# Hybrid layer: attention and state-space scan over 576 tokens, output projection

A Trainium2 kernel in Tile, and a series of changes to it. Each change is traced through the code, then its result is given.

The input projection runs in blocks of 128 features: `dense` accumulates 16 k-steps per half of the 576 columns in one bank, with weights and activations each split into two F32R parts by `split_next` and `prep`. All other work (norms, attention tasks, convolutions, `scan_task`, gating, mixing) is written as Python generators that `Schedule.tick` resumes between the k-steps, so a `yield n` sets where a task's instructions are traced among the matmuls and the other tasks. Tiles come from hand-kept lists: 28 `slots`, 8 `rslots`, 8 PSUM `banks` and 12 `tiny`. Data order comes from the traced order, from which the framework derives the semaphores, and from Python flags such as `ready["R"]`, `grp.bc`, `grp.h` and `grp.done`. The output projection then sums an attention half and an SSM half into the `part` tiles.

## The inputs

The reference program's inputs, by name, type and shape:

~~~text
x_prompt: float32 [1, 512, 2048]
x_sample: float32 [8, 8, 2048]
cache_k: float32 [1, 8, 128, 4, 64]
cache_v: float32 [1, 8, 128, 4, 64]
state_conv: float32 [1, 8, 3, 3072]
state_ssm: float32 [1, 8, 32, 64, 128]
norm_pre: float32 [1, 2048]
w_in: float32 [1, 2048, 9760]
attn_sink: float32 [1, 32]
attn_norm: float32 [1, 2048]
conv_w: float32 [1, 4, 3072]
conv_b: float32 [1, 3072]
dt_bias: float32 [1, 32]
a_log: float32 [1, 32]
d_skip: float32 [1, 32]
ssm_norm: float32 [1, 2048]
w_out: float32 [1, 4096, 2048]
norm_post: float32 [1, 2048]
~~~

## The kernel

This version passes the check below. Parts that the changes do not touch are left out, as marked.

~~~python
from contextlib import ExitStack
import numpy as np
import concourse.bass as bass
import concourse.tile as tile
from concourse import mybir
from concourse._compat import with_exitstack
F32 = mybir.dt.float32
F32R = mybir.dt.float32r
AF = mybir.ActivationFunctionType
ALU = mybir.AluOpType
PSUM = bass.MemoryType.PSUM
DRAM = bass.MemoryType.DRAM
P = 128
T = 576
TP = 512
TS = 64
D = 2048
KB = 16
EPS = 1e-6
NEG = -1e30
SPLITS = ((0, 288), (288, 288))
_Q, _K, _V, _G, _Z, _X, _DT = 0, 2048, 2304, 2560, 4608, 6656, 9728
def _pair_cols(base, j):
    a = 16 * (j // 8) + j % 8
    return np.r_[base + 64 * a: base + 64 * a + 64, base + 64 * (a + 8): base + 64 * (a + 8) + 64]
def _block_order():
    cols, names = [], []
    def add(name, c):
        names.append(name)
        cols.append(c)
    def xbc(g):
        add(("B", g), np.arange(_X + 2048 + 128 * g, _X + 2048 + 128 * g + 128))
        add(("C", g), np.arange(_X + 2560 + 128 * g, _X + 2560 + 128 * g + 128))
        for i in range(4):
            add(("x", g, i), np.arange(_X + 512 * g + 128 * i, _X + 512 * g + 128 * i + 128))
    def zb(g):
        for i in range(4):
            add(("z", g, i), np.arange(_Z + 512 * g + 128 * i, _Z + 512 * g + 128 * i + 128))
# ... lines 39 to 50 left out
NAMES, COLS = _block_order()
NBLK = len(NAMES)
def xbc_col(name):
    if name[0] == "x":
        return 4 * name[1] + name[2]
    return (16 if name[0] == "B" else 20) + name[1]
class Schedule:
    def __init__(self):
        self.t = 0
        self.tasks = []
    def spawn(self, gen, delay=0):
        self.tasks.append([self.t + delay, gen])
    def tick(self):
        self.t += 1
        for task in list(self.tasks):
            while task[0] <= self.t:
                try:
                    task[0] = self.t + next(task[1])
                except StopIteration:
                    self.tasks.remove(task)
                    break
    def until(self, cond):
        n = 0
        while not cond():
            self.tick()
            n += 1
            assert n < 5000, "stuck"
    def drain(self):
        self.until(lambda: not self.tasks)
class Slots:
    def __init__(self, sch, tiles):
        self.sch, self.free, self.n = sch, list(tiles), len(tiles)
        self.low = self.n
        self.names = {t.name for t in tiles}
    def _pop(self):
        self.low = min(self.low, len(self.free) - 1)
        return self.free.pop(0)
    def get(self, keep=0):
        while len(self.free) <= keep:
            yield 1
        return self._pop()
    def take(self, keep=0):
        self.sch.until(lambda: len(self.free) > keep)
        return self._pop()
    def put(self, *tiles):
        for t in tiles:
            assert t.name in self.names and not any(t.name == f.name for f in self.free), t.name
            self.free.append(t)
class Banks(Slots):
    held = 0
    def get(self):
        while len(self.free) <= max(0, 2 - self.held):
            yield 1
        return self._pop()
    def dense(self):
        self.held += 1
        return self.take()
    def done(self, *tiles):
        self.held -= len(tiles)
        self.put(*tiles)
def wait(cond):
    while not cond():
        yield 1
@with_exitstack
def kern(ctx: ExitStack, tc: tile.TileContext, a: dict, o: dict):
    nc = tc.nc
    V, S, G, PE = nc.vector, nc.scalar, nc.gpsimd, nc.tensor
    dma = nc.sync.dma_start
    ctx.enter_context(tc.manual_schedule())
    def pool(name, bufs=1, **kw):
        return ctx.enter_context(tc.tile_pool(name=name, bufs=bufs, **kw))
# ... lines 122 to 124 left out
    def sb(name, shape, dtype=F32):
        return cst.tile(shape, dtype, name=name, tag=name)
    def const(name, shape):
        t = sb("c_" + name, shape)
        dma(t, a[name])
        return t
    sch = Schedule()
    NS, NR, NW = 28, 8, 3
    W_ = 604
    slots = Slots(sch, [sb(f"s{i}", [P, W_]) for i in range(NS)])
    rslots = Slots(sch, [sb(f"r{i}", [P, 512], F32R) for i in range(NR)])
    banks = Banks(sch, [psp.tile([P, 512], F32, name=f"bank{i}", tag=f"bank{i}") for i in range(8)])
    tiny = Slots(sch, [sb(f"t{i}", [P, 8]) for i in range(12)])
    raw = [sb(f"raw{i}", [P, 1024]) for i in range(3)]
    wH = [sb(f"wH{i}", [P, 1024], F32R) for i in range(NW)]
    wL = [sb(f"wL{i}", [P, 1024], F32R) for i in range(NW)]
    X = [sb(f"x{i}", [P, 2, T], F32R) for i in range(KB)]
    m_d = [dr.tile([P, T], F32, name=f"m_d{j}", tag=f"m_d{j}") for j in range(32)]
    aT_d = dr.tile([32, T], F32, name="aT_d", tag="aT_d")
    eT_d = dr.tile([32, T], F32, name="eT_d", tag="eT_d")
    order = [a["win"][i, c] for i in range(NBLK) for c in range(2)]
    order += [a["wout"][c, h, k] for h in range(2) for c in range(KB) for k in range(2)]
    loaded, split = [0], [0]
    def load_next():
        s = loaded[0]
        if s < len(order):
            dma(raw[s % 3], order[s])
            loaded[0] += 1
    def split_next():
        s = split[0]
        if s < len(order):
            assert s < loaded[0]
            if s == len(order) - 1:
                for q in range(2):
                    src = raw[s % 3][:, 512 * q:512 * q + 512]
                    S.copy(wlast[q], src)
                    V.tensor_tensor(wlast[2 + q], src, wlast[q].bitcast(F32), ALU.subtract)
            else:
                S.copy(wH[s % NW], raw[s % 3])
                (G if s % 4 == 1 and s > 4 else V).tensor_tensor(wL[s % NW], raw[s % 3], wH[s % NW].bitcast(F32), ALU.subtract)
            split[0] += 1
            load_next()
    wlast = []
    def w_piece(s, k):
        c = slice(128 * k, 128 * k + 128)
        if s == len(order) - 1:
            c = slice(128 * (k % 4), 128 * (k % 4) + 128)
            return wlast[k // 4][:, c], wlast[2 + k // 4][:, c]
        return wH[s % NW][:, c], wL[s % NW][:, c]
    def mm3(out, h, l, x, t0, n, start, stop):
        PE.matmul(out, h, x[:, 0, t0:t0 + n], start=start, stop=False)
        PE.matmul(out, h, x[:, 1, t0:t0 + n], start=False, stop=False)
        PE.matmul(out, l, x[:, 0, t0:t0 + n], start=False, stop=stop)
    nblk = [0]
    ready = {"dt": False, "R": False}
    xfree = [0]
    def unit(i, pt, part, kb):
        s = 2 * i + kb // 8
        assert s < split[0]
        t0, n = SPLITS[part]
        h, l = w_piece(s, kb % 8)
        mm3(pt[:, :n], h, l, X[kb], t0, n, kb == 0, kb == KB - 1)
    def dense(evac, before=None, both=False, last=False, release=True):
        i = nblk[0]
        nblk[0] += 1
        if both:
            pts = [banks.dense(), banks.dense()]
            for kb in range(KB):
                if before:
                    before(kb)
                for part in range(2):
                    sch.tick()
                    unit(i, pts[part], part, kb)
                if kb == 2 or kb == 9:
                    split_next()
            for part in range(2):
                t0, n = SPLITS[part]
                evac(pts[part], t0, n)
            if release:
                banks.done(*pts)
            return
        for part in range(2):
            pt = banks.dense()
            for kb in range(KB):
                sch.tick()
                unit(i, pt, part, kb)
                if (part, kb) in ((0, 6), (1, 9)):
                    split_next()
                if last and part:
                    xfree[0] = kb + 1
            t0, n = SPLITS[part]
            evac(pt, t0, n)
            banks.done(pt)
    def evac_mul(dst):
        def f(pt, t0, n):
            sch.until(lambda: ready["R"])
            V.tensor_tensor(dst[:, t0:t0 + n], pt[:, :n], R[:, t0:t0 + n], ALU.mult)
        return f
    def pieces(t0, n):
        return [(t, min(P, t0 + n - t)) for t in range(t0, t0 + n, P)]
    def inv_rms(acc, nfeat, r, t0=0, nt=T):
        pt = yield from banks.get()
        pc = pieces(t0, nt)
        for c, (t, n) in enumerate(pc):
            PE.matmul(pt[:n, c:c + 1], acc[:, t:t + n], ones[:, 0:1], start=True, stop=True)
        yield 1
        tv = yield from tiny.get()
        tt = yield from tiny.get()
        k = len(pc)
        v, t, r = tv[:, :k], tt[:, :k], r[:, :k]
        V.memset(v, 1.0)
        m = pc[-1][1]
        V.tensor_scalar(v[:, 0:k - 1], pt[:, 0:k - 1], 1.0 / nfeat, EPS, op0=ALU.mult, op1=ALU.add)
        V.tensor_scalar(v[:m, k - 1:k], pt[:m, k - 1:k], 1.0 / nfeat, EPS, op0=ALU.mult, op1=ALU.add)
        banks.put(pt)
        yield 1
        S.activation(r, v, AF.Sqrt)
        yield 3
        V.reciprocal(r, r)
        V.tensor_tensor(t, r, r, ALU.mult)
        V.scalar_tensor_tensor(t, t, -0.5, v, op0=ALU.mult, op1=ALU.mult)
        V.scalar_tensor_tensor(r, t, 1.5, r, op0=ALU.add, op1=ALU.mult)
        tiny.put(tv, tt)
        yield 4
    def spread(r, out, t0=0, nt=T):
        pc = pieces(t0, nt)
        for g in (pc[:4], pc[4:]):
            if not g:
                continue
            pa = yield from banks.get()
            s0, w = g[0][0], sum(n for _, n in g)
            for t, n in g:
                c = (t - t0) // P
                PE.matmul(pa[:, t - s0:t - s0 + n], r[:n, c:c + 1].broadcast_to([n, P]), ident[:n, :n], start=True, stop=True)
            yield 1
            if w > 64:
                S.copy(out[:, s0:s0 + w], pa[:, :w])
            else:
                V.tensor_copy(out[:, s0:s0 + w], pa[:, :w])
            banks.put(pa)
        yield 2
    xr = []
    def load_x(kb):
        t = slots.take()
        dma(t[:, :T], a["xT"][:, kb])
        xr.append(t)
    gpre = const("gpre", [P, KB])
    load_x(0)
    wd = slots.take()
    dma(wd[:, :512], a["wdt"])
    load_next()
    for kb in range(1, 6):
        load_x(kb)
    load_next()
    for kb in range(6, KB):
        load_x(kb)
        if kb == 12:
            load_next()
    ident = const("ident", [P, P])
    ones = sb("ones", [P, P])
    G.memset(ones, 1.0)
    R = sb("R", [P, T])
    wdt = [rslots.take(), rslots.take()]
    wdr = [t.rearrange("p (k c) -> p k c", k=8) for t in wdt]
    pdt = [banks.take(), banks.take()]
    def prep(kb):
        x = xr[kb][:, :T]
        S.activation(X[kb][:, 0], x, AF.Copy, scale=gpre[:, kb:kb + 1])
        V.scalar_tensor_tensor(X[kb][:, 1], x, gpre[:, kb:kb + 1], X[kb][:, 0].bitcast(F32), op0=ALU.mult, op1=ALU.subtract)
        if kb % 2:
            G.tensor_tensor(x, x, x, ALU.mult)
    def before(kb):
        if kb == 0:
            prep(0)
            for q in range(2):
                src = wd[:, 256 * q:256 * q + 256].rearrange("p (k c) -> p k c", k=8)
                S.copy(wdr[q][:, :, 0:32], src)
                V.tensor_tensor(wdr[q][:, :, 32:64], src, wdr[q][:, :, 0:32].bitcast(F32), ALU.subtract)
            split_next()
            prep(1)
            slots.put(wd)
        if kb + 2 < KB:
            prep(kb + 2)
        if kb == 3:
            split_next()
        for part, (t0, n) in enumerate(SPLITS):
            w = wdr[kb // 8][:, kb % 8]
            PE.matmul(pdt[part][:64, :n], w, X[kb][:, 0, t0:t0 + n], start=kb == 0, stop=False)
            PE.matmul(pdt[part][:64, :n], w, X[kb][:, 1, t0:t0 + n], start=False, stop=kb == KB - 1)
    def rms_x():
        for kb in range(0, KB, 2):
            S.activation(xr[kb][:, :T], xr[kb][:, :T], AF.Square)
            yield 1
        for kb in range(2, KB, 2):
            V.tensor_tensor(xr[0][:, :T], xr[0][:, :T], xr[kb][:, :T], ALU.add)
            if kb < 10:
                G.tensor_tensor(xr[1][:, :T], xr[1][:, :T], xr[kb + 1][:, :T], ALU.add)
            else:
                V.tensor_tensor(xr[0][:, :T], xr[0][:, :T], xr[kb + 1][:, :T], ALU.add)
            yield 2
        V.tensor_tensor(xr[0][:, :T], xr[0][:, :T], xr[1][:, :T], ALU.add)
        slots.put(*xr[1:])
        r = yield from tiny.get()
        yield 2
        yield from inv_rms(xr[0], D, r)
        slots.put(xr[0])
        yield from spread(r, R)
        tiny.put(r)
        V.tensor_tensor(kn0[:, :T], kn0[:, :T], R, ALU.mult)
        V.tensor_tensor(vn0[:, :T], vn0[:, :T], R, ALU.mult)
        ready["R"] = True
    def evac_raw(dst):
        def f(pt, t0, n):
            S.copy(dst[:, t0:t0 + n], pt[:, :n])
        return f
    kn0 = slots.take()
    assert NAMES[0] == ("k", 0) and NAMES[1] == ("v", 0)
    dense(evac_raw(kn0), before=before, both=True)
    vn0 = slots.take()
    dtr = slots.take()
    h = TP - 288
    S.copy(dtr[:64, :288], pdt[0][:64, :288])
    S.copy(dtr[:64, 288:T], pdt[1][:64, :288])
    banks.put(*pdt)
    rslots.put(*wdt)
    sch.spawn(rms_x())
    dense(evac_raw(vn0))
    W5 = [P, 5, 32]
    tri = const("tri", [P, P])
    stri = const("stri", [P, P])
    btri = const("btri", [TS, TS])
    bstri = const("bstri", [TS, TS])
    bsel2 = const("bsel2", [P, 8])
    ii64 = const("ii64", [64, 32])
    dt_ = sb("dt", W5)
    a_tok = sb("a_tok", W5)
    de = sb("de", W5)
    dch = sb("dch", [P, 12, 32])
    dskip = const("dskip", [P, KB])
    cw = const("convwb", [P, 24, 5])
    tails = sb("tails", [P, 24, 9, 3])
    dma(tails[:, :, 1:9], a["stconv"])
    def dt_task():
        dtb = yield from slots.get()
        yield from wait(lambda: ready["R"])
        V.tensor_tensor(dtr[:64, :T], dtr[:64, :T], R[:64], ALU.mult)
        yield 2
        An = dtb[:, 32:64]
        dma(dtb[:, 0:32], a["dtb"])
        dma(An, a["alog"])
        V.tensor_scalar(cw, cw, 0.5, None, op0=ALU.mult)
        pd = yield from banks.get()
        for c in range(5):
            n = min(P, T - P * c)
            PE.matmul(pd[:n, 32 * c:32 * c + 32], dtr[:64, P * c:P * c + n], ii64, start=True, stop=True)
        slots.put(dtr)
        yield 4
        S.activation(An, An, AF.Exp)
        big = yield from slots.get()
        big2 = yield from slots.get()
        xd, u, s_ = (big[:, 160 * k:160 * k + 160].rearrange("p (c h) -> p c h", c=5) for k in range(3))
        s2, q_, dA = (big2[:, 160 * k:160 * k + 160].rearrange("p (c h) -> p c h", c=5) for k in range(3))
        V.memset(xd[:, 4], 0.0)
# ... lines 388 to 394 left out
        yield 3
        V.tensor_scalar(s_, u, 2.0, None, op0=ALU.add)
        V.reciprocal(s_, s_)
        V.tensor_tensor(s_, u, s_, ALU.mult)
        V.tensor_tensor(s2, s_, s_, ALU.mult)
        V.tensor_scalar(q_, s2, 1.0 / 19, None, op0=ALU.mult)
        yield 4
        for k in range(8, 0, -1):
# ... lines 403 to 405 left out
        V.scalar_tensor_tensor(q_, q_, 1.0, s_, op0=ALU.add, op1=ALU.mult)
        V.tensor_scalar(xd, xd, 0.0, None, op0=ALU.max)
        V.scalar_tensor_tensor(dt_, q_, 2.0, xd, op0=ALU.mult, op1=ALU.add)
        V.scalar_tensor_tensor(dA, dt_, -1.0, An.unsqueeze(1).broadcast_to(W5), op0=ALU.mult, op1=ALU.mult)
# ... lines 410 to 413 left out
        for c in range(5):
            n = P if c < 4 else TS
            t1, t2 = (tri, stri) if c < 4 else (btri, bstri)
            hs = slice(32 * c, 32 * c + 32)
            PE.matmul(pA[:n, hs], t1, dA[:n, c], start=True, stop=True)
            PE.matmul(pB[:n, hs], t2, dA[:n, c], start=True, stop=True)
            o_, f_ = (pC, P * c) if c < 4 else (pA, 256)
            PE.matmul(o_[:32, f_:f_ + n], dA[:n, c], t1, start=True, stop=True)
        yield 1
        for sl, c0, c1 in ((slice(0, P), 0, 4), (slice(0, TS), 4, 5)):
            V.tensor_copy(a_tok[sl, c0:c1], pA[sl, 32 * c0:32 * c1].rearrange("p (c h) -> p c h", h=32))
            S.activation(de[sl, c0:c1], pB[sl, 32 * c0:32 * c1].rearrange("p (c h) -> p c h", h=32), AF.Exp)
        aT, eT = dtb[:, :T], big[:, :T]
# ... lines 427 to 454 left out
    class Sums:
        def __init__(self):
            self.acc, self.seen = None, {}
        def add(self, src, c0, n):
            if self.acc is None:
                self.acc = yield from slots.get()
            yield 1
            first = not self.seen.get(c0)
            self.seen[c0] = True
            if first:
                S.activation(self.acc[:, c0:c0 + n], src, AF.Square)
            else:
                sq = yield from slots.get()
                S.activation(sq[:, :n], src, AF.Square)
                yield 3
                G.tensor_tensor(self.acc[:, c0:c0 + n], self.acc[:, c0:c0 + n], sq[:, :n], ALU.add)
                slots.put(sq)
        def finish(self, nfeat, r):
            yield wait_sums[0]
            yield from inv_rms(self.acc[:, :T], nfeat, r)
            slots.put(self.acc)
    vts = sb("vts", [P, 2, P])
    class Pair:
        def __init__(self, pr):
            self.pr, self.kready, self.vready = pr, False, False
            self.q, self.sg, self.nq, self.npv = {}, {}, 0, 0
    class Block:
        def __init__(self):
            self.po, self.asked, self.nq, self.nv = None, False, 0, 0
    sumA = Sums()
    attn_done = [0]
    def k_task(st):
        kn = st.kn
        yield from wait(lambda: ready["R"])
        st.kHH = []
        for hf in range(2):
# ... lines 491 to 496 left out
            G.memset(st.kL[hf][64 - 64 * hf:128 - 64 * hf].bitcast(F32), 0.0)
        yield 3
        for hf in range(2):
            r0 = slice(64 * hf, 64 * hf + 64)
            V.tensor_tensor(st.kL[hf][r0], kn[r0, :TP], st.kHH[hf][r0].bitcast(F32), ALU.subtract)
        dma(o["kp"][:, st.pr], kn[:, TP - P:TP])
        dma(o["ks"][st.pr, :, :, 0:120], a["ckT"][st.pr, :, :, 8:P])
        dma(o["ks"][st.pr, :, :, 120:P], kn[:, TP:T].rearrange("p (b t) -> p b t", b=8))
        yield 2
        st.kready = True
    def v_task(st, vn):
        yield from wait(lambda: ready["R"])
        pa = yield from banks.get()
        pb = yield from banks.get()
        st.vt = yield from slots.get()
        for c in range(4):
            PE.transpose(pa[:, P * c:P * c + P], vn[:, P * c:P * c + P], ident)
        PE.transpose(pb[:TS, :P], vn[:, TP:T], ident)
        dma(o["vp"][:, st.pr], vn[:, TP - P:TP])
        yield 1
        S.copy(st.vt[:, :512], pa)
        V.tensor_copy(vts[:TS, st.pr], pb[:TS, :P])
        banks.put(pa, pb)
        slots.put(vn)
        dma(o["vs"][st.pr, 0:120], a["cv"][st.pr, 8:P])
        for b in range(8):
            dma(o["vs"][st.pr, 120:P, b], vts[8 * b:8 * b + 8, st.pr])
        yield 2
        st.vready = True
    def q_task(st, jj, qn):
        qA = yield from rslots.get()
        qB = yield from rslots.get()
        S.copy(qA[0:64], qn[0:64, :TP])
        S.copy(qB[64:128], qn[64:128, :TP])
        G.tensor_copy(st.qs[:, :512].rearrange("p (b j t) -> p b j t", b=8, j=8)[:, :, jj], qn[:, TP:T].rearrange("p (b t) -> p b t", b=8))
        yield 3
        V.tensor_tensor(qA[64:128], qn[0:64, :TP], qA[0:64].bitcast(F32), ALU.subtract)
        V.tensor_tensor(qB[0:64], qn[64:128, :TP], qB[64:128].bitcast(F32), ALU.subtract)
        slots.put(qn)
        yield 6
        st.q[jj] = (qA, qB)
    def g_task(st, jj, gh):
        sg = yield from slots.get()
        S.activation(sg[:, :T], gh[:, :T], AF.Tanh, scale=0.5)
        yield 3
        V.scalar_tensor_tensor(sg[:, :T], sg[:, :T], 1.0, gh[:, :T], op0=ALU.add, op1=ALU.mult)
        slots.put(gh)
        yield 2
        G.tensor_copy(st.sgs[:, TS * jj:TS * jj + TS], sg[:, TP:T])
        st.sg[jj] = sg
    def qb_task(st, jj, qb, u):
        j = 8 * st.pr + jj
        yield from wait(lambda: st.kready and st.vready and jj in st.q)
        qA, qB = st.q[jj]
        n = 256 if qb else 128
        c0 = 256 - n
        k0 = 128 * (qb + 1) - n
        qc = slice(128 * qb, 128 * qb + 128)
        if u.po is None and not u.asked:
            u.asked = True
            u.po = yield from banks.get()
        yield from wait(lambda: u.po is not None)
        sc = yield from banks.get()
        for hf, qt in ((0, qA), (1, qB)):
            out = sc[:, 256 * hf + c0:256 * hf + 256]
            PE.matmul(out, qt[:, qc], st.kHH[hf][:, k0:k0 + n], start=True, stop=False)
            PE.matmul(out, qt[:, qc], st.kL[hf][:, k0:k0 + n], start=False, stop=True)
        u.nq += 1
        if u.nq == 4:
# ... lines 566 to 574 left out
        for hf in range(2):
            V.tensor_tensor_reduce(p_[:, hf, c0:], sc[:, 256 * hf + c0:256 * hf + 256], mask2[:, c0:],
                                   1.0, -3e38, ALU.add, ALU.max, mx[:, hf:hf + 1])
        banks.put(sc)
        V.scalar_tensor_tensor(nm, mx, -0.125, nsinkb[:, 2 * j:2 * j + 2], op0=ALU.mult, op1=ALU.min)
        V.tensor_tensor(es, nm, sinkb[:, 2 * j:2 * j + 2], ALU.add)
        yield 3
        for hf in range(2):
            S.activation(p_[:, hf, c0:], p_[:, hf, c0:], AF.Exp, bias=nm[:, hf:hf + 1], scale=0.125,
                         accum_out=den[:, hf:hf + 1])
        S.activation(es, es, AF.Exp)
        yield 4
        V.tensor_tensor(den, den, es, ALU.add)
        V.reciprocal(den, den)
        for hf in range(2):
            V.tensor_scalar(p_[:, hf, c0:], p_[:, hf, c0:], den[:, hf:hf + 1], None, op0=ALU.mult)
        tiny.put(tn)
        yield 6
        pt = yield from banks.get()
        nk = n // 128
        for hf in range(2):
            for k in range(nk):
                PE.transpose(pt[:, 128 * (hf * nk + k):128 * (hf * nk + k) + 128],
                             p_[:, hf, c0 + 128 * k:c0 + 128 * k + 128], ident)
        yield 1
        pT = yield from slots.get()
        slots.put(pslot)
        S.copy(pT[:, :256 * nk], pt[:, :256 * nk])
        banks.put(pt)
        yield 6
# ... lines 605 to 611 left out
    def o_task(st, jj, u):
        j = 8 * st.pr + jj
        yield from wait(lambda: u.nv == 4 and jj in st.sg)
        yield 1
        sg = st.sg[jj]
# ... lines 617 to 626 left out
    def smp_task(st):
        pr = st.pr
        own, ck, cv = [], [], []
        for h in range(2):
            for src, dst in (("ckT", ck), ("cv", cv)):
# ... lines 632 to 634 left out
                dma(dst[h], a[src][pr, :, 4 * h:4 * h + 4])
        yield from wait(lambda: len(st.q) == 8 and st.kready and st.vready)
        osb = yield from banks.get()
        done = []
        def one(b):
            sc = yield from banks.get()
# ... lines 641 to 682 left out
        for b in range(8):
            sch.spawn(one(b))
            yield 8
        yield from wait(lambda: len(done) == 8 and len(st.sg) == 8)
        yield 2
        ms = yield from slots.get()
# ... lines 689 to 698 left out
        attn_done[0] += 1
    def next_block(name, evac, **kw):
        assert NAMES[nblk[0]] == name, (NAMES[nblk[0]], name)
        dense(evac, **kw)
# ... lines 703 to 729 left out
    def attn_end():
        yield from wait(lambda: attn_done[0] == 18)
        yield from sumA.finish(4 * D, rs[0])
        ready["attn"] = True
    sch.spawn(attn_end())
    class Group:
        def __init__(self, g):
            self.g, self.x, self.nx, self.hs = g, [], 0, {}
            self.bc, self.h, self.nc = {}, {}, 0
            self.done = set()
            self.y = {}
    def conv_task(grp, name, U, k):
# ... lines 742 to 744 left out
        y = yield from slots.get()
        S.activation(y[:, :600], U[:, 0:600], AF.Identity, scale=cw[:, k, 0:1], bias=cw[:, k, 4:5])
        yield 3
        for w in range(1, 4):
            V.scalar_tensor_tensor(y[:, :600], U[:, w:w + 600], cw[:, k, w:w + 1], y[:, :600], op0=ALU.mult, op1=ALU.add)
            yield 2
        S.activation(U[:, :600], y[:, :600], AF.Tanh)
# ... lines 752 to 754 left out
        def smp(t):
            return t[:, 515:603].rearrange("p (b w) -> p b w", w=11)[:, :, 0:8]
# ... lines 757 to 760 left out
        yield 2
        grp.bc[name[0] if name[0] != "x" else name[2]] = dst
    def conv_block(grp, name):
        k = xbc_col(name)
        U = slots.take()
# ... lines 766 to 768 left out
        def f(pt, t0, n):
            m = min(t0 + n, TP) - t0
            V.tensor_tensor(U[:, 3 + t0:3 + t0 + m], pt[:, :m], R[:, t0:t0 + m], ALU.mult)
            if m < n:
                V.tensor_tensor(Us[:, :, 3:11], pt[:, m:n].rearrange("p (b w) -> p b w", w=8),
                                R[:, TP:].rearrange("p (b w) -> p b w", w=8), ALU.mult)
        next_block(name, f)
        sch.spawn(conv_task(grp, name, U, k), 1)
    def scan_task(grp, c):
        g = grp.g
        n, c0 = (P, P * c) if c < 4 else (TS, TP)
        cs = slice(c0, c0 + n)
        h8 = slice(8 * g, 8 * g + 8)
        yield from wait(lambda: ready["dt"] and len(grp.bc) == 6 and (c < 2 or c - 2 in grp.done))
        B, C = grp.bc["B"], grp.bc["C"]
        Xg = [grp.bc[i] for i in range(4)]
        Ms = [(yield from slots.get()), (yield from slots.get())]
        Mv = [m[:, :512].rearrange("p (h l) -> p h l", h=4) for m in Ms]
        for q in range(2):
            dma(Mv[q][:n, :, :n], bass.AP(tensor=aT_d.tensor, offset=aT_d.offset + (8 * g + 4 * q) * T + c0,
                                          ap=[[0, n], [T, 4], [1, n]]))
        Es = yield from slots.get()
        E = Es[:, :512].rearrange("p (i l) -> p i l", i=4)
        for hf in range(2):
            dma(E[64 * hf:64 * hf + 64, :, :n],
                bass.AP(tensor=eT_d.tensor, offset=eT_d.offset + (8 * g + hf) * T + c0, ap=[[0, 64], [2 * T, 4], [1, n]]))
        px = yield from banks.get()
        pb = yield from banks.get()
        for i in range(4):
            PE.transpose(px[:n, P * i:P * i + P], Xg[i][:, cs], ident)
        PE.transpose(pb[:n, 0:P], B[:, cs], ident)
        PE.matmul(pb[:n, P:P + n], B[:, cs], C[:, cs], start=True, stop=True)
        yield 2
        xs_ = yield from slots.get()
        xes = yield from slots.get()
        sms = yield from slots.get()
        xdt = xs_[:, :512].rearrange("p (h d) -> p h d", h=8)
        xde = xes[:, :512].rearrange("p (h d) -> p h d", h=8)
        Bt, cbm = sms[:, 0:P], sms[:, P:2 * P]
        V.tensor_tensor(xdt[:n], px[:n].rearrange("p (h d) -> p h d", h=8),
                        dt_[:n, c, h8].unsqueeze(2).broadcast_to([n, 8, 64]), ALU.mult)
        banks.put(px)
        V.tensor_tensor(cbm[:n, :n], pb[:n, P:P + n], (tri if c < 4 else btri)[:n, :n], ALU.mult)
        S.copy(Bt[:n], pb[:n, 0:P])
        banks.put(pb)
        yield 2
        G.tensor_tensor(xde[:n], xdt[:n], de[:n, c, h8].unsqueeze(2).broadcast_to([n, 8, 64]), ALU.mult)
        for q in range(2):
            for h in range(4):
                k = 8 * g + 4 * q + h
                G.tensor_scalar(Mv[q][:n, h, :n], Mv[q][:n, h, :n], a_tok[:n, c, k:k + 1], 0.0, op0=ALU.subtract, op1=ALU.min)
            yield 3
            S.activation(Mv[q][:n, :, :n], Mv[q][:n, :, :n], AF.Exp)
        for q in range(2):
            yield 2
            V.tensor_tensor(Mv[q][:n, :, :n], Mv[q][:n, :, :n], cbm[:n, :n].unsqueeze(1).broadcast_to([n, 4, n]), ALU.mult)
        yield 6
        py = yield from banks.get()
        pyv = py.rearrange("p (i l) -> p i l", i=4)[:, :, :n]
        for i in range(4):
            for hf in range(2):
                h = 2 * i + hf
                PE.matmul(py[64 * hf:64 * hf + 64, P * i:P * i + n], xdt[:n, h], Mv[h // 4][:n, h % 4, :n],
                          start=True, stop=True)
        slots.put(*Ms, xs_)
        if c < 4:
            if c:
                yield from wait(lambda: c - 1 in grp.h)
                hprev = grp.h[c - 1]
                pi = yield from banks.get()
# ... lines 839 to 847 left out
            if c:
                V.tensor_tensor(hn[:, :512], hn[:, :512], pS, ALU.add)
            else:
                S.copy(hn[:, :512], pS)
            banks.put(pS)
# ... lines 853 to 860 left out
            if c:
# ... lines 862 to 864 left out
                yadd = E
            else:
                yadd = pyv
        else:
            yield from sample(grp, n, cs, C, Bt, xes, E)
            slots.put(xes, sms)
            V.tensor_tensor(E[:, :, :TS], E[:, :, :TS], pyv, ALU.add)
            yadd = E
        for i in range(4):
            k = 4 * g + i
            V.scalar_tensor_tensor(Xg[i][:, cs], Xg[i][:, cs], dskip[:, k:k + 1], yadd[:, i, :n], op0=ALU.mult, op1=ALU.add)
        banks.put(py)
        slots.put(Es)
# ... lines 878 to 881 left out
    def sample(grp, n, cs, C, Bt, xes, E):
# ... lines 883 to 885 left out
        BR = yield from rslots.get()
        BH, BL = BR[:, 0:P], BR[:, P:2 * P]
# ... lines 888 to 925 left out
        for w in range(2):
            for b in range(4 * w, 4 * w + 4):
                sch.spawn(seq(b))
                yield 6
            yield from wait(lambda: cnt[w] == 4)
            yield 2
            yi = yield from slots.get()
# ... lines 933 to 942 left out
            banks.put(pq)
        yield from wait(lambda: len(fin) == 8)
        rslots.put(Xs, BR)
    def z_task(grp, i, zh, sums):
# ... lines 947 to 950 left out
        slots.put(zh)
        yield from wait(lambda: len(grp.done) == 5)
        yield 2
        x = grp.bc[i]
        G.tensor_tensor(th[:, :T], th[:, :T], x[:, :T], ALU.mult)
        slots.put(x)
# ... lines 957 to 959 left out
    def z_end(grp, sums):
        yield from wait(lambda: len(grp.y) == 4)
        g = grp.g
        yield from sums.finish(4 * 512, rs[1 + g])
# ... lines 964 to 970 left out
        slots.put(Rt)
        ready["ssm", g] = True
    def gate(grp):
        sums = Sums()
        for i in range(4):
            zh = slots.take()
            next_block(("z", grp.g, i), evac_mul(zh), last=(grp.g == 3 and i == 3))
            sch.spawn(z_task(grp, i, zh, sums), 1)
        sch.spawn(z_end(grp, sums))
    prev = None
    for g in range(4):
        grp = Group(g)
        for name in (("B", g), ("C", g), ("x", g, 0), ("x", g, 1), ("x", g, 2), ("x", g, 3)):
            conv_block(grp, name)
        if prev is not None:
            gate(prev)
        for c in range(5):
            sch.spawn(scan_task(grp, c), 2 + 3 * c)
        prev = grp
    mixed = [0]
    gam = [const("ganorm", [P, KB]), const("gssm", [P, KB])]
    gpost = const("gpost", [P, KB])
    for t in gam:
        V.tensor_scalar(t, t, 0.5, None, op0=ALU.mult)
    def mix_task(h):
        queue = []
        asked = [0]
        def stage():
            yield from wait(lambda: ready.get("attn"))
            for k in range(KB):
                if h == 1 and k % 4 == 0:
                    yield from wait(lambda: ready.get(("ssm", k // 4)))
                yield from wait(lambda: len(queue) < 9)
                m = yield from slots.get()
                dma(m[:, :T], m_d[16 * h + k])
                queue.append((k, m, sch.t + 8))
        sch.spawn(stage())
        for k in range(KB):
            yield from wait(lambda: queue and sch.t >= queue[0][2] and xfree[0] > k)
            k_, m, _ = queue.pop(0)
            assert k_ == k
            S.activation(X[k][:, 0], m[:, :T], AF.Copy, scale=gam[h][:, k:k + 1])
            yield 1
            V.scalar_tensor_tensor(X[k][:, 1], m[:, :T], gam[h][:, k:k + 1], X[k][:, 0].bitcast(F32), op0=ALU.mult, op1=ALU.subtract)
            slots.put(m)
            mixed[0] += 1
    RA = []
    def attn_scale():
        yield from wait(lambda: ready.get("attn"))
        RA.append((yield from slots.get()))
        yield from spread(rs[0], RA[0])
        ready["RA"] = True
    sch.spawn(attn_scale())
    sch.spawn(mix_task(0))
    gate(prev)
    part = []
    def evac_attn(c):
        def f(pt, t0, n):
            sch.until(lambda: ready.get("RA"))
            V.tensor_tensor(part[c][:, t0:t0 + n], pt[:, :n], RA[0][:, t0:t0 + n], ALU.mult)
        return f
    def phase(h, c, evac, **kw):
        if c == 0:
            dense(evac, before=lambda kb: sch.until(lambda: mixed[0] > 16 * h + kb), both=True, **kw)
            xfree[0] = 0
        else:
            dense(evac, **kw)
    for c in range(KB):
        part.append(slots.take())
        if c == KB - 1:
            sch.spawn(mix_task(1))
        phase(0, c, evac_attn(c), last=c == KB - 1)
    slots.put(RA[0])
    wlast += [rslots.take() for _ in range(4)]
# ... lines 1045 to 1047 left out
    RO = R
# ... lines 1049 to 1061 left out
    def evac_out(c):
        def f(pt, t0, n):
            V.tensor_tensor(part[c][:, t0:t0 + n], part[c][:, t0:t0 + n], pt[:, :n], ALU.add)
            sch.spawn(out_task(c, 0 if t0 == 0 else 1), 1)
        return f
    def x_task(p):
        t0, n = SPLITS[p]
        for c in range(0, KB, 2):
            x = yield from slots.get()
            dma(x[:, :2 * n].rearrange("p (c t) -> p c t", c=2), a["xT"][:, c:c + 2, t0:t0 + n])
            xres[p][c] = x
    def end_task(p):
        t0, n = SPLITS[p]
        yield from wait(lambda: post[p] == KB)
        yield 2
        yield from inv_rms(accO, D, rs[5], t0, n)
        yield from spread(rs[5], RO, t0, n)
        r = RO[:, t0:t0 + n]
        for c in range(0, KB, 2):
            yield from wait(lambda: c in xres[p])
            x = xres[p][c]
            for k in range(2):
                v = part[c + k][:, t0:t0 + n]
                E_ = G if c % 8 == 6 else V
# ... lines 1086 to 1113 left out
def lay_out(inp):
    g = {k: np.ascontiguousarray(v) for k, v in inp.items()}
    f = np.float32
    def feat(v):
        return v.reshape(-1, P).T
# ... lines 1119 to 1145 left out
    a["ii64"] = np.tile(np.eye(32, dtype=f), (2, 1))
# ... lines 1147 to 1153 left out
    a["bsel2"] = np.tile(si // 8 == np.arange(8)[None, :], (2, 1)).astype(f)
# ... lines 1155 to 1161 left out
OUTS = {
# ... lines 1163 to 1165 left out
def assemble(r):
    y = r["yT"].transpose(1, 0, 2).reshape(D, T).T
    yp, ys = y[:TP].reshape(1, TP, D), y[TP:].reshape(8, 8, D)
    kp = r["kp"].transpose(2, 1, 0).reshape(1, 1, P, 4, 64)
    vp = r["vp"].transpose(2, 1, 0).reshape(1, 1, P, 4, 64)
    ks = r["ks"].transpose(2, 3, 0, 1).reshape(1, 8, P, 4, 64)
    vs = r["vs"].transpose(2, 1, 0, 3).reshape(1, 8, P, 4, 64)
    cv = r["conv"].transpose(2, 3, 1, 0).reshape(9, 3, 3072)
    cp, cs = cv[:1][None], cv[1:][None]
    sp = r["sp"].transpose(0, 2, 1).reshape(1, 1, 32, 64, P)
    ss = r["ss"].transpose(2, 0, 3, 1).reshape(1, 8, 32, 64, P)
    return tuple(np.ascontiguousarray(t) for t in (yp, ys, kp, vp, cp, sp, ks, vs, cs, ss))
def kernel(**inputs):
    import concourse.bacc as bacc
    from concourse.bass_utils import run_bass_kernel_spmd
    nc = bacc.Bacc("TRN2", target_bir_lowering=False, num_devices=1)
    arr = lay_out(inputs)
    a = {k: nc.dram_tensor(f"in_{k}_dram", v.shape, mybir.dt.from_np(v.dtype), kind="ExternalInput").ap() for k, v in arr.items()}
    o = {k: nc.dram_tensor(f"out_{k}_dram", s, F32, kind="ExternalOutput").ap() for k, s in OUTS.items()}
    with tile.TileContext(nc) as tc:
        kern(tc, a, o)
    r = run_bass_kernel_spmd(nc, [{f"in_{k}_dram": v for k, v in arr.items()}], core_ids=[0])
    return assemble({k: r.results[0][f"out_{k}_dram"] for k in OUTS})
~~~

## The check

Each version is built for the chip and then run in the instruction-level simulator with its race detector on. The run must end, and the outputs must be finite and agree with the reference within bounds. A version can fail by a data race (a PSUM bank conflict among them), a semaphore race, a deadlock, NaN or inf, wrong values, a read of memory that it has not written, or a refusal by the build. The simulator fills memory that was never written with NaN and refuses most reads of bytes that still belong to an earlier tile. Tile gives a tile its slot at its first write; tiles of one tag take their slots in the order in which the code first writes them, while other ready work may be reordered; a deadlock over slots is found when the kernel is built.

## Change 1, to the kernel above

This one passes the check and is taken as given; some later changes start from it.

~~~diff
--- before.py
+++ after.py
@@ -589,7 +589,7 @@
         for hf in range(2):
             V.tensor_scalar(p_[:, hf, c0:], p_[:, hf, c0:], den[:, hf:hf + 1], None, op0=ALU.mult)
         tiny.put(tn)
-        yield 6
+        yield 7
         pt = yield from banks.get()
         nk = n // 128
         for hf in range(2):
@@ -779,7 +779,7 @@
         n, c0 = (P, P * c) if c < 4 else (TS, TP)
         cs = slice(c0, c0 + n)
         h8 = slice(8 * g, 8 * g + 8)
-        yield from wait(lambda: ready["dt"] and len(grp.bc) == 6 and (c < 2 or c - 2 in grp.done))
+        yield from wait(lambda: ready["dt"] and len(grp.bc) == 6 and (c < 1 or c - 1 in grp.done))
         B, C = grp.bc["B"], grp.bc["C"]
         Xg = [grp.bc[i] for i in range(4)]
         Ms = [(yield from slots.get()), (yield from slots.get())]
@@ -792,6 +792,7 @@
         for hf in range(2):
             dma(E[64 * hf:64 * hf + 64, :, :n],
                 bass.AP(tensor=eT_d.tensor, offset=eT_d.offset + (8 * g + hf) * T + c0, ap=[[0, 64], [2 * T, 4], [1, n]]))
+        yield 8
         px = yield from banks.get()
         pb = yield from banks.get()
         for i in range(4):
~~~

## Change 2, on top of change 1

~~~diff
--- before.py
+++ after.py
@@ -161,9 +161,12 @@
                     V.tensor_tensor(wlast[2 + q], src, wlast[q].bitcast(F32), ALU.subtract)
             else:
                 S.copy(wH[s % NW], raw[s % 3])
-                (G if s % 4 == 1 and s > 4 else V).tensor_tensor(wL[s % NW], raw[s % 3], wH[s % NW].bitcast(F32), ALU.subtract)
+                V.tensor_tensor(wL[s % NW], raw[s % 3], wH[s % NW].bitcast(F32), ALU.subtract)
             split[0] += 1
-            load_next()
+            sch.spawn(load_task(), 5)
+    def load_task():
+        load_next()
+        yield 1
     wlast = []
     def w_piece(s, k):
         c = slice(128 * k, 128 * k + 128)
@@ -184,7 +187,7 @@
         t0, n = SPLITS[part]
         h, l = w_piece(s, kb % 8)
         mm3(pt[:, :n], h, l, X[kb], t0, n, kb == 0, kb == KB - 1)
-    def dense(evac, before=None, both=False, last=False, release=True):
+    def dense(evac, before=None, both=False, last=False, at=(2, 9)):
         i = nblk[0]
         nblk[0] += 1
         if both:
@@ -195,13 +198,12 @@
                 for part in range(2):
                     sch.tick()
                     unit(i, pts[part], part, kb)
-                if kb == 2 or kb == 9:
+                if kb in at:
                     split_next()
             for part in range(2):
                 t0, n = SPLITS[part]
                 evac(pts[part], t0, n)
-            if release:
-                banks.done(*pts)
+            banks.done(*pts)
             return
         for part in range(2):
             pt = banks.dense()
@@ -268,6 +270,10 @@
         t = slots.take()
         dma(t[:, :T], a["xT"][:, kb])
         xr.append(t)
+    ones = sb("ones", [P, P])
+    G.memset(ones, 1.0)
+    warm = sb("warm", [P, 1])
+    S.activation(warm, ones[:, 0:1], AF.Copy)
     gpre = const("gpre", [P, KB])
     load_x(0)
     wd = slots.take()
@@ -281,8 +287,6 @@
         if kb == 12:
             load_next()
     ident = const("ident", [P, P])
-    ones = sb("ones", [P, P])
-    G.memset(ones, 1.0)
     R = sb("R", [P, T])
     wdt = [rslots.take(), rslots.take()]
     wdr = [t.rearrange("p (k c) -> p k c", k=8) for t in wdt]
@@ -293,6 +297,17 @@
         V.scalar_tensor_tensor(X[kb][:, 1], x, gpre[:, kb:kb + 1], X[kb][:, 0].bitcast(F32), op0=ALU.mult, op1=ALU.subtract)
         if kb % 2:
             G.tensor_tensor(x, x, x, ALU.mult)
+    def add_x(e, d, kb):
+        e.tensor_tensor(xr[d][:, :T], xr[d][:, :T], xr[kb][:, :T], ALU.add)
+    def squares(kb):
+        if kb % 2 == 0:
+            S.activation(xr[kb][:, :T], xr[kb][:, :T], AF.Square)
+            if kb:
+                add_x(V, 0, kb)
+        elif 1 < kb < 9:
+            add_x(G, 1, kb)
+        elif kb > 9:
+            add_x(V, 0, kb - 2)
     def before(kb):
         if kb == 0:
             prep(0)
@@ -305,27 +320,23 @@
             slots.put(wd)
         if kb + 2 < KB:
             prep(kb + 2)
-        if kb == 3:
+        if kb == 5:
             split_next()
+        if kb >= 4:
+            squares(kb - 4)
         for part, (t0, n) in enumerate(SPLITS):
             w = wdr[kb // 8][:, kb % 8]
             PE.matmul(pdt[part][:64, :n], w, X[kb][:, 0, t0:t0 + n], start=kb == 0, stop=False)
             PE.matmul(pdt[part][:64, :n], w, X[kb][:, 1, t0:t0 + n], start=False, stop=kb == KB - 1)
     def rms_x():
-        for kb in range(0, KB, 2):
-            S.activation(xr[kb][:, :T], xr[kb][:, :T], AF.Square)
+        for kb in range(12, KB):
+            squares(kb)
             yield 1
-        for kb in range(2, KB, 2):
-            V.tensor_tensor(xr[0][:, :T], xr[0][:, :T], xr[kb][:, :T], ALU.add)
-            if kb < 10:
-                G.tensor_tensor(xr[1][:, :T], xr[1][:, :T], xr[kb + 1][:, :T], ALU.add)
-            else:
-                V.tensor_tensor(xr[0][:, :T], xr[0][:, :T], xr[kb + 1][:, :T], ALU.add)
-            yield 2
-        V.tensor_tensor(xr[0][:, :T], xr[0][:, :T], xr[1][:, :T], ALU.add)
+        add_x(V, 0, 15)
+        add_x(V, 0, 1)
         slots.put(*xr[1:])
         r = yield from tiny.get()
-        yield 2
+        yield 14
         yield from inv_rms(xr[0], D, r)
         slots.put(xr[0])
         yield from spread(r, R)
@@ -339,7 +350,7 @@
         return f
     kn0 = slots.take()
     assert NAMES[0] == ("k", 0) and NAMES[1] == ("v", 0)
-    dense(evac_raw(kn0), before=before, both=True)
+    dense(evac_raw(kn0), before=before, both=True, at=(11, 14))
     vn0 = slots.take()
     dtr = slots.take()
     h = TP - 288
@@ -368,7 +379,7 @@
         dtb = yield from slots.get()
         yield from wait(lambda: ready["R"])
         V.tensor_tensor(dtr[:64, :T], dtr[:64, :T], R[:64], ALU.mult)
-        yield 2
+        yield 8
         An = dtb[:, 32:64]
         dma(dtb[:, 0:32], a["dtb"])
         dma(An, a["alog"])
@@ -506,6 +517,7 @@
         st.kready = True
     def v_task(st, vn):
         yield from wait(lambda: ready["R"])
+        yield 8
         pa = yield from banks.get()
         pb = yield from banks.get()
         st.vt = yield from slots.get()
@@ -589,7 +601,7 @@
         for hf in range(2):
             V.tensor_scalar(p_[:, hf, c0:], p_[:, hf, c0:], den[:, hf:hf + 1], None, op0=ALU.mult)
         tiny.put(tn)
-        yield 7
+        yield 6
         pt = yield from banks.get()
         nk = n // 128
         for hf in range(2):
@@ -817,13 +829,13 @@
         for q in range(2):
             for h in range(4):
                 k = 8 * g + 4 * q + h
-                G.tensor_scalar(Mv[q][:n, h, :n], Mv[q][:n, h, :n], a_tok[:n, c, k:k + 1], 0.0, op0=ALU.subtract, op1=ALU.min)
+                V.tensor_scalar(Mv[q][:n, h, :n], Mv[q][:n, h, :n], a_tok[:n, c, k:k + 1], 0.0, op0=ALU.subtract, op1=ALU.min)
             yield 3
             S.activation(Mv[q][:n, :, :n], Mv[q][:n, :, :n], AF.Exp)
         for q in range(2):
             yield 2
             V.tensor_tensor(Mv[q][:n, :, :n], Mv[q][:n, :, :n], cbm[:n, :n].unsqueeze(1).broadcast_to([n, 4, n]), ALU.mult)
-        yield 6
+        yield 9
         py = yield from banks.get()
         pyv = py.rearrange("p (i l) -> p i l", i=4)[:, :, :n]
         for i in range(4):
@@ -986,7 +998,7 @@
         if prev is not None:
             gate(prev)
         for c in range(5):
-            sch.spawn(scan_task(grp, c), 2 + 3 * c)
+            sch.spawn(scan_task(grp, c), 2 + 30 * c if g < 3 or c < 3 else 60 + 30 * c)
         prev = grp
     mixed = [0]
     gam = [const("ganorm", [P, KB]), const("gssm", [P, KB])]
~~~

The change folds the squares of xr into the first dense block, delays weight loads through load_task, moves work from G to V, and alters several yields and spawn delays. Two things are to be checked: whether each raw piece is loaded before split_next reads it, and whether both parts of vn0 are evacuated before rms_x multiplies vn0 by R.

Setup calls `load_next` three times, so `loaded[0]` starts at 3. Each split spawns a `load_task` that fires 5 ticks later. Splits fall at ticks 0, 10, 24 and 30 of the first block, and 7 and 26 ticks into the second, that is 39 and 58. Each of these gaps exceeds 5, so in these two blocks piece s is loaded when `split_next` reads it.

`rms_x` is spawned just before `dense(evac_raw(vn0))`. It resumes in ticks 1 to 4 for `squares`, in 5 for the last adds, in 19 after `yield 14`, in 20, 21, 24 and 28 inside `inv_rms`, in 29 and 30 inside `spread`, and in 32 after `yield 2`.

The block evacuates columns 0 to 287 after tick 16. Tick 32 is the `sch.tick()` before the last `unit` of part 1, so `evac(pt, t0, n)` for columns 288 to 575 is still to come when `V.tensor_tensor(vn0[:, :T], vn0[:, :T], R, ALU.mult)` reads all 576. `vn0` is a slot tile not used before: half of the bytes read were never written, and the later copy leaves them unscaled.

Verdict: it reads memory that it has not written, or goes out of bounds.

Result: the version read memory that it had not written, or went out of bounds.

~~~text
RuntimeError: Attempt to read data for sbuf tensor s18_83 (id: 24) accessed memory that's partially uninitialized
~~~

## Change 3, on top of change 1

~~~diff
--- before.py
+++ after.py
@@ -161,9 +161,12 @@
                     V.tensor_tensor(wlast[2 + q], src, wlast[q].bitcast(F32), ALU.subtract)
             else:
                 S.copy(wH[s % NW], raw[s % 3])
-                (G if s % 4 == 1 and s > 4 else V).tensor_tensor(wL[s % NW], raw[s % 3], wH[s % NW].bitcast(F32), ALU.subtract)
+                V.tensor_tensor(wL[s % NW], raw[s % 3], wH[s % NW].bitcast(F32), ALU.subtract)
             split[0] += 1
-            load_next()
+            sch.spawn(load_task(), 5)
+    def load_task():
+        load_next()
+        yield 1
     wlast = []
     def w_piece(s, k):
         c = slice(128 * k, 128 * k + 128)
@@ -184,7 +187,7 @@
         t0, n = SPLITS[part]
         h, l = w_piece(s, kb % 8)
         mm3(pt[:, :n], h, l, X[kb], t0, n, kb == 0, kb == KB - 1)
-    def dense(evac, before=None, both=False, last=False, release=True):
+    def dense(evac, before=None, both=False, last=False, at=(2, 9)):
         i = nblk[0]
         nblk[0] += 1
         if both:
@@ -195,13 +198,12 @@
                 for part in range(2):
                     sch.tick()
                     unit(i, pts[part], part, kb)
-                if kb == 2 or kb == 9:
+                if kb in at:
                     split_next()
             for part in range(2):
                 t0, n = SPLITS[part]
                 evac(pts[part], t0, n)
-            if release:
-                banks.done(*pts)
+            banks.done(*pts)
             return
         for part in range(2):
             pt = banks.dense()
@@ -268,6 +270,10 @@
         t = slots.take()
         dma(t[:, :T], a["xT"][:, kb])
         xr.append(t)
+    ones = sb("ones", [P, P])
+    G.memset(ones, 1.0)
+    warm = sb("warm", [P, 1])
+    S.activation(warm, ones[:, 0:1], AF.Copy)
     gpre = const("gpre", [P, KB])
     load_x(0)
     wd = slots.take()
@@ -281,8 +287,6 @@
         if kb == 12:
             load_next()
     ident = const("ident", [P, P])
-    ones = sb("ones", [P, P])
-    G.memset(ones, 1.0)
     R = sb("R", [P, T])
     wdt = [rslots.take(), rslots.take()]
     wdr = [t.rearrange("p (k c) -> p k c", k=8) for t in wdt]
@@ -293,6 +297,17 @@
         V.scalar_tensor_tensor(X[kb][:, 1], x, gpre[:, kb:kb + 1], X[kb][:, 0].bitcast(F32), op0=ALU.mult, op1=ALU.subtract)
         if kb % 2:
             G.tensor_tensor(x, x, x, ALU.mult)
+    def add_x(e, d, kb):
+        e.tensor_tensor(xr[d][:, :T], xr[d][:, :T], xr[kb][:, :T], ALU.add)
+    def squares(kb):
+        if kb % 2 == 0:
+            S.activation(xr[kb][:, :T], xr[kb][:, :T], AF.Square)
+            if kb:
+                add_x(V, 0, kb)
+        elif 1 < kb < 9:
+            add_x(G, 1, kb)
+        elif kb > 9:
+            add_x(V, 0, kb - 2)
     def before(kb):
         if kb == 0:
             prep(0)
@@ -305,32 +320,29 @@
             slots.put(wd)
         if kb + 2 < KB:
             prep(kb + 2)
-        if kb == 3:
+        if kb == 5:
             split_next()
+        if kb >= 4:
+            squares(kb - 4)
         for part, (t0, n) in enumerate(SPLITS):
             w = wdr[kb // 8][:, kb % 8]
             PE.matmul(pdt[part][:64, :n], w, X[kb][:, 0, t0:t0 + n], start=kb == 0, stop=False)
             PE.matmul(pdt[part][:64, :n], w, X[kb][:, 1, t0:t0 + n], start=False, stop=kb == KB - 1)
     def rms_x():
-        for kb in range(0, KB, 2):
-            S.activation(xr[kb][:, :T], xr[kb][:, :T], AF.Square)
+        for kb in range(12, KB):
+            squares(kb)
             yield 1
-        for kb in range(2, KB, 2):
-            V.tensor_tensor(xr[0][:, :T], xr[0][:, :T], xr[kb][:, :T], ALU.add)
-            if kb < 10:
-                G.tensor_tensor(xr[1][:, :T], xr[1][:, :T], xr[kb + 1][:, :T], ALU.add)
-            else:
-                V.tensor_tensor(xr[0][:, :T], xr[0][:, :T], xr[kb + 1][:, :T], ALU.add)
-            yield 2
-        V.tensor_tensor(xr[0][:, :T], xr[0][:, :T], xr[1][:, :T], ALU.add)
+        add_x(V, 0, 15)
+        add_x(V, 0, 1)
         slots.put(*xr[1:])
         r = yield from tiny.get()
-        yield 2
+        yield 14
         yield from inv_rms(xr[0], D, r)
         slots.put(xr[0])
         yield from spread(r, R)
         tiny.put(r)
         V.tensor_tensor(kn0[:, :T], kn0[:, :T], R, ALU.mult)
+        yield from wait(lambda: nblk[0] > 2)
         V.tensor_tensor(vn0[:, :T], vn0[:, :T], R, ALU.mult)
         ready["R"] = True
     def evac_raw(dst):
@@ -339,7 +351,7 @@
         return f
     kn0 = slots.take()
     assert NAMES[0] == ("k", 0) and NAMES[1] == ("v", 0)
-    dense(evac_raw(kn0), before=before, both=True)
+    dense(evac_raw(kn0), before=before, both=True, at=(11, 14))
     vn0 = slots.take()
     dtr = slots.take()
     h = TP - 288
@@ -368,7 +380,7 @@
         dtb = yield from slots.get()
         yield from wait(lambda: ready["R"])
         V.tensor_tensor(dtr[:64, :T], dtr[:64, :T], R[:64], ALU.mult)
-        yield 2
+        yield 8
         An = dtb[:, 32:64]
         dma(dtb[:, 0:32], a["dtb"])
         dma(An, a["alog"])
@@ -506,6 +518,7 @@
         st.kready = True
     def v_task(st, vn):
         yield from wait(lambda: ready["R"])
+        yield 8
         pa = yield from banks.get()
         pb = yield from banks.get()
         st.vt = yield from slots.get()
@@ -589,7 +602,7 @@
         for hf in range(2):
             V.tensor_scalar(p_[:, hf, c0:], p_[:, hf, c0:], den[:, hf:hf + 1], None, op0=ALU.mult)
         tiny.put(tn)
-        yield 7
+        yield 6
         pt = yield from banks.get()
         nk = n // 128
         for hf in range(2):
@@ -817,13 +830,13 @@
         for q in range(2):
             for h in range(4):
                 k = 8 * g + 4 * q + h
-                G.tensor_scalar(Mv[q][:n, h, :n], Mv[q][:n, h, :n], a_tok[:n, c, k:k + 1], 0.0, op0=ALU.subtract, op1=ALU.min)
+                V.tensor_scalar(Mv[q][:n, h, :n], Mv[q][:n, h, :n], a_tok[:n, c, k:k + 1], 0.0, op0=ALU.subtract, op1=ALU.min)
             yield 3
             S.activation(Mv[q][:n, :, :n], Mv[q][:n, :, :n], AF.Exp)
         for q in range(2):
             yield 2
             V.tensor_tensor(Mv[q][:n, :, :n], Mv[q][:n, :, :n], cbm[:n, :n].unsqueeze(1).broadcast_to([n, 4, n]), ALU.mult)
-        yield 6
+        yield 9
         py = yield from banks.get()
         pyv = py.rearrange("p (i l) -> p i l", i=4)[:, :, :n]
         for i in range(4):
@@ -986,7 +999,7 @@
         if prev is not None:
             gate(prev)
         for c in range(5):
-            sch.spawn(scan_task(grp, c), 2 + 3 * c)
+            sch.spawn(scan_task(grp, c), 2 + 30 * c if g < 3 or c < 3 else 60 + 30 * c)
         prev = grp
     mixed = [0]
     gam = [const("ganorm", [P, KB]), const("gssm", [P, KB])]
~~~

The change folds the squares of xr into the first dense block, delays loads through load_task, moves work from G to V, retimes tasks, and makes rms_x wait on nblk before scaling vn0. Two things are to be checked: whether nblk[0] > 2 holds only after both parts of vn0 are evacuated, and whether each raw piece is loaded before split_next reads it.

`nblk[0] += 1` stands at the top of `dense`, so the count is 2 during `dense(evac_raw(vn0))` and becomes 3 only when a third call begins. The main flow is sequential, and the second call returns after its evacs of columns 0 to 287 and 288 to 575. `rms_x` reaches the wait in its 32nd tick, before the last `unit` of part 1, and there it yields. The third call raises the count before its first `sch.tick()`, which lets the multiply be traced behind both copies. `evac_mul` asks for `ready["R"]` only after a block's matmuls, so a third block's start does not wait on `rms_x`.

Three `load_next` calls in setup give `loaded[0]` = 3, and every split adds a load 5 ticks later. Splits fall at ticks 0, 10, 24 and 30, then 39 and 58; later `dense` blocks keep positions at least 12 ticks apart. Each of these gaps exceeds 5, so in these blocks piece s is present at split s, and piece s + 3 enters `raw[s % 3]` only after split s has read it.

Verdict: it passes the check.

Result: the version passed the check.

## Change 4, on top of change 3

~~~diff
--- before.py
+++ after.py
@@ -270,10 +270,6 @@
         t = slots.take()
         dma(t[:, :T], a["xT"][:, kb])
         xr.append(t)
-    ones = sb("ones", [P, P])
-    G.memset(ones, 1.0)
-    warm = sb("warm", [P, 1])
-    S.activation(warm, ones[:, 0:1], AF.Copy)
     gpre = const("gpre", [P, KB])
     load_x(0)
     wd = slots.take()
@@ -287,6 +283,8 @@
         if kb == 12:
             load_next()
     ident = const("ident", [P, P])
+    ones = sb("ones", [P, P])
+    G.memset(ones, 1.0)
     R = sb("R", [P, T])
     wdt = [rslots.take(), rslots.take()]
     wdr = [t.rearrange("p (k c) -> p k c", k=8) for t in wdt]
~~~

The change moves the allocation and G.memset of ones to after the ident load and removes the warm tile with its S.activation. Two things are to be checked: whether ones is filled before inv_rms or any other reader uses it, and whether no later instruction depends on warm or on the activation that wrote it.

`G.memset(ones, 1.0)` now follows the `ident` load and still belongs to setup, ahead of `wdt`, `prep` and the first `dense`. The reader named here is `inv_rms`, whose matmul takes `ones[:, 0:1]`. Its first run is in `rms_x`, which is spawned after `dense(evac_raw(kn0), ...)` has returned, 32 ticks later. The name `ones` is bound by then, and the memset is traced ahead of that matmul. The framework records the read after the write and makes PE wait on G. All 128 columns are therefore 1.0 at the read.

`warm` is a `[P, 1]` tile with an allocation and one write; both go together. The write is a Copy of a column of `ones` and has no accumulator output, so its only data product was `warm` itself. Its other effect lies in the activation tables. The Trainium skill's ScalarE page says that the compiler back end puts a table load before every activation that needs one, and that copy is in every set. The first `S.activation` in `prep` thus has its table without the removed line. The load may move, but no value that `prep` computes depends on where it stands.

Verdict: it passes the check.

Result: the version passed the check.

## Change 5, on top of change 3

~~~diff
--- before.py
+++ after.py
@@ -836,7 +836,7 @@
         for q in range(2):
             yield 2
             V.tensor_tensor(Mv[q][:n, :, :n], Mv[q][:n, :, :n], cbm[:n, :n].unsqueeze(1).broadcast_to([n, 4, n]), ALU.mult)
-        yield 9
+        yield 6
         py = yield from banks.get()
         pyv = py.rearrange("p (i l) -> p i l", i=4)[:, :, :n]
         for i in range(4):
@@ -999,7 +999,7 @@
         if prev is not None:
             gate(prev)
         for c in range(5):
-            sch.spawn(scan_task(grp, c), 2 + 30 * c if g < 3 or c < 3 else 60 + 30 * c)
+            sch.spawn(scan_task(grp, c), 2 + 3 * c)
         prev = grp
     mixed = [0]
     gam = [const("ganorm", [P, KB]), const("gssm", [P, KB])]
~~~

The change shortens the wait before py in scan_task from yield 9 to yield 6 and spawns all chunks of every group at 2 + 3 * c ticks. Two things are to be checked: whether the products in Mv are complete before the matmuls into py read them, and whether slots and banks always come free for the earlier-spawned scan_task chunks and the tasks beside them.

Both `V.tensor_tensor(Mv[q][:n, :, :n], ...)` products and the eight matmuls that read `Mv[h // 4][:n, h % 4, :n]` stand in one generator, the products first. A `yield` chooses how many ticks of other tasks are traced between them; it cannot swap them. The framework sees the read after write on each tile of `Ms` and makes PE wait on V's semaphore. As the Trainium skill's PSUM page states, an increment attached to the producing engine instruction fires on its completion. Six ticks or nine, the products are finished before they are read.

The chunks now spawn at ticks 2, 5, 8, 11 and 14, yet `c - 1 in grp.done` stands before the first `slots.get` and lets one through at a time. A chunk that waits there holds no slot and no bank. Up to `py`, the running chunk takes `Ms` (2), `Es`, `xs_`, `xes` and `sms`, six of 28, and it gives `px` and `pb` back before it asks for `py`. Early spawning therefore adds no holder, and chunks 3 and 4 of group 3, freed from 150 and 180, bring `len(grp.done) == 5` sooner.

Verdict: it passes the check.

Result: the version passed the check.
